# A change to a kernel

A Trainium2 kernel in raw Bass. Each change is traced through the code before it is run; then its result is given, and at the end why.

## The inputs

From the reference program:

~~~python
D_MODEL = 1024
BATCH = 1
SEQ = 1024
DEPTH = 2
DEC_BATCH = 8
DEC_SEQ = 1
PAST_LEN = 1024
PAGE_SIZE = 128
N_MIXERS = 2
N_ATTN_LAYERS = (DEPTH + N_MIXERS - 1) // N_MIXERS
N_RET_LAYERS = DEPTH // N_MIXERS
ATTN_HEAD_DIM = 64
ATTN_HEADS = D_MODEL // ATTN_HEAD_DIM
ATTN_KV_HEADS = 4
WINDOW = 128
ROPE_THETA = 10000.0
RET_KEY_DIM = 256
RET_HEADS = D_MODEL // RET_KEY_DIM
RET_VALUE_DIM = 2 * RET_KEY_DIM
RET_CHUNK = 128
D_FF = 256 * ((8 * D_MODEL // 3 + 255) // 256)
CONV_WIDTH = 3
LN_EPS = 1e-5
GN_EPS = 1e-5
DEEPNORM_ALPHA = (2.0 * DEPTH) ** 0.25
DEEPNORM_BETA = (8.0 * DEPTH) ** -0.25
kernel_name = 'swa_sink_retention_convffn_step'
_drawn_inputs = setup_inputs
def setup_inputs(seed: int = 0) -> dict:
    key = jax.random.key(seed)
    ks = jax.random.split(key, 20)
    def nrm(k, shape, scale):
        return jax.random.normal(k, shape, jnp.float32) * scale
    qkv_dim = (ATTN_HEADS + 2 * ATTN_KV_HEADS) * ATTN_HEAD_DIM
    ret_in_dim = 2 * RET_HEADS * RET_KEY_DIM + 2 * RET_HEADS * RET_VALUE_DIM
    return {
        'x_prompt': nrm(ks[0], (BATCH, SEQ, D_MODEL), 1.0),
        'x_sample': nrm(ks[1], (DEC_BATCH, DEC_SEQ, D_MODEL), 1.0),
        'cache_k_win': nrm(ks[2], (N_ATTN_LAYERS, DEC_BATCH, WINDOW, ATTN_KV_HEADS, ATTN_HEAD_DIM), 1.0),
        'cache_v_win': nrm(ks[3], (N_ATTN_LAYERS, DEC_BATCH, WINDOW, ATTN_KV_HEADS, ATTN_HEAD_DIM), 1.0),
        'state_ret': nrm(ks[4], (N_RET_LAYERS, DEC_BATCH, RET_HEADS, RET_KEY_DIM, RET_VALUE_DIM), 0.1),
        'state_conv': nrm(ks[5], (DEPTH, DEC_BATCH, CONV_WIDTH - 1, D_FF), 1.0),
        'attn_w_qkv': nrm(ks[6], (N_ATTN_LAYERS, D_MODEL, qkv_dim), D_MODEL ** -0.5),
        'attn_sinks': nrm(ks[7], (N_ATTN_LAYERS, ATTN_HEADS), 0.5),
        'attn_w_o': nrm(ks[8], (N_ATTN_LAYERS, ATTN_HEADS * ATTN_HEAD_DIM, D_MODEL), DEEPNORM_BETA * (ATTN_HEADS * ATTN_HEAD_DIM) ** -0.5),
        'ret_w_in': nrm(ks[9], (N_RET_LAYERS, D_MODEL, ret_in_dim), D_MODEL ** -0.5),
        'ret_w_o': nrm(ks[10], (N_RET_LAYERS, RET_HEADS * RET_VALUE_DIM, D_MODEL), DEEPNORM_BETA * (RET_HEADS * RET_VALUE_DIM) ** -0.5),
        'ffn_w_in': nrm(ks[11], (DEPTH, D_MODEL, 2 * D_FF), D_MODEL ** -0.5),
        'ffn_conv_w': nrm(ks[12], (DEPTH, CONV_WIDTH, D_FF), CONV_WIDTH ** -0.5),
        'ffn_conv_b': nrm(ks[13], (DEPTH, D_FF), 0.02),
        'ffn_w_out': nrm(ks[14], (DEPTH, D_FF, D_MODEL), DEEPNORM_BETA * D_FF ** -0.5),
        'ln_mix_g': 1.0 + nrm(ks[15], (DEPTH, D_MODEL), 0.02),
        'ln_mix_b': nrm(ks[16], (DEPTH, D_MODEL), 0.02),
        'ln_ffn_g': 1.0 + nrm(ks[17], (DEPTH, D_MODEL), 0.02),
        'ln_ffn_b': nrm(ks[18], (DEPTH, D_MODEL), 0.02),
    }
def setup_inputs(seed=0):
    import zlib
    import numpy as np
    out = dict(_drawn_inputs(seed))
    spreads = {}
    factors = {'attn_sinks': 46.471, 'ffn_conv_b': 8.0}
    for name, (base, spread) in spreads.items():
        noise = np.random.default_rng([zlib.crc32(name.encode()), seed]).standard_normal(out[name].shape)
        drawn = base * np.exp(spread * noise) if base else spread * noise
        out[name] = __import__('jax').numpy.asarray(drawn.astype(out[name].dtype))
    for name, factor in factors.items():
        out[name] = (out[name] * factor).astype(out[name].dtype)
    return out
~~~

## The kernel

This version passes the check below. Parts that the changes do not touch are left out, as marked.

~~~python
import math
import numpy as np
import concourse.bass as bass
from concourse import mybir
from contextlib import ExitStack
F32 = mybir.dt.float32
F32R = mybir.dt.float32r
ALU = mybir.AluOpType
ACT = mybir.ActivationFunctionType
AXX = mybir.AxisListType.X
P = 128
D = 1024
# ... lines 13 to 16 left out
NCH = 3
# ... lines 18 to 23 left out
RH = 4
# ... lines 25 to 38 left out
NI = RH * NB
# ... lines 40 to 56 left out
def columns(c):
    return slice(c * CH, (c + 1) * CH)
# ... lines 59 to 75 left out
    for ch in range(NCH):
# ... lines 77 to 82 left out
    for ch in range(NCH):
# ... lines 84 to 100 left out
LAST_USE = [max(head_jobs().index(KT * ch + ft) for ch in range(NCH) for ft in (2 * j, 2 * j + 1)) for j in range(4)]
def job_order():
# ... lines 103 to 111 left out
    jobs += [("p", RH - 1, j, ch) for j, ch in last_head_jobs()]
    jobs += [("o", h, q) for h in range(RH - 1) for q in head_jobs()]
# ... lines 114 to 117 left out
def unit_table():
# ... lines 119 to 156 left out
    for i, j in enumerate(LAST_ROWS):
        whole(n + i, (0, 2, 3, 1)[i % 4] if i < 8 else i - 8, J["p", RH - 1, j, NCH - 1])
    n += NT
    s_o = n
    for h in range(RH):
        for j in range(4):
            whole(n + j, j, J["o", h, head_jobs()[LAST_USE[j]]] if h < RH - 1 else J["o3", 0, 2 * KT + 2 * j + 1])
# ... lines 164 to 171 left out
    for _, half, pos, end in UNITS:
# ... lines 173 to 197 left out
def ret_slab(h, j):
    return S_R + BATCH_ROWS.index(j) if h == 0 else S_R + 2 * END_T[RET] + LAST_ROWS.index(j)
# ... lines 200 to 213 left out
FFN_SEMS = {
    "hb0": ("S", "x_in0", 16), "hb1": ("S", "x_in1", 16), "hb2": ("S", "x_in2", 16), "hs_in0": ("S", "x_in3", 16),
    "hs_in1": ("T", "turn_in", 32), "hp0": ("T", "cache_in", 32 * NG), "hp1": ("T", "table_in", 80),
    "xt_raw": ("T", "small", 3 * NB * NG), "xt_hi": ("T", "small2", NB * NG), "xt_lo": ("T", "inv", NB * NG),
# ... lines 218 to 220 left out
    "rt_silu": ("T", "shifted", GH * NB * NG), "back_hi": ("T", "v_in", NB * NG), "back_lo": ("T", "back", (NB + 1) * NG),
# ... lines 222 to 258 left out
def bank_table():
    bank, before, held = {}, {}, {}
    for n, key in enumerate(JOBS):
# ... lines 262 to 277 left out
        elif kind == "p":
            b = 2 + BATCH_ROWS.index(key[2]) if key[1] == 0 else (J[key] - J["p", RH - 1, 4, 0]) % 3
# ... lines 280 to 284 left out
        before[key] = held.get(b)
# ... lines 286 to 290 left out
    h, pair, ch = PAIRS[n]
# ... lines 292 to 296 left out
def fillers():
    out = []
    jobs = [("p", RH - 1, j, ch) for j, ch in last_head_jobs()][LEAD:]
# ... lines 300 to 302 left out
    jobs = [("o", h, q) for h in range(RH - 1) for q in head_jobs()]
# ... lines 304 to 310 left out
FILL = fillers()
def split_plan():
    first = {}
    for key in JOBS:
        if key[0] == "p" and key[1] == RH - 1:
            first.setdefault(S_R + 2 * END_T[RET] + LAST_ROWS.index(key[2]), J[key])
        if key[0] in ("o", "o3"):
            first.setdefault(S_O + 4 * (key[1] if key[0] == "o" else RH - 1) + key[2] % KT // 2, J[key])
    plan, done = {}, U_R + 2 * BATCH + 7 * PAIRS_RET
    for i in range(NI):
        for k in range(1, 5):
            if FILL[i][k]:
                job = J[FILL[i][k][-1]]
                due = sum(d <= job for d in DUE[:U_F1])
                need = sum(first.get(slab, 0) <= job + 4 for slab, _, _, _ in UNITS[:U_F1])
                done = max(done, min(due, max(done + 1, need)))
            plan[i, k] = done
    return plan
PLAN = split_plan()
def planned_slabs(i, k):
    return UNITS[PLAN[i, k] - 1][0] + 1
SAMPLES_BACK = (11, 19, 27, 33)
SAMPLES_PUT = (17, 19, 27, 33)
HEADS_SPLIT = (15, 16, 17, 19, 20, 21, 24, 26, 27, 31, 32, 33)
SEMS = ("w_mean raw_in0 raw_in1 raw_in2 hi_done lo_pool lo_done jobs x_in0 x_in1 x_in2 x_in3 c_in e_in g_in x_hi x_lo yadd "
        "n_sum n_acc n_mean n_half n_cent n_sq n_sum2 n_var n_std n_inv n_scaled n_dx n_px n_x n_hi n_lo y_out "
        "f_in border a_in conv keep silu gate f_out w_sum "
        "p_in prod rot plain out_r0 out_r1 out_p0 out_p1").split()
ATT_SEMS = ("table_in turn_in cache_in rope_t v_in v_fp qk back t_hi t_lo score shifted small small2 expd "
            "inv probs pt pt_in heads heads_hi heads_lo kv_out win_out s_sc s_scc "
            "s_tr s_mx s_ex s_p s_pt s_ptc s_o s_of s_oh s_ol dchain").split()
RET_SEMS = ("m_in dec_in cq0 cq1 cv cg0 cg1 turned q_hi q_lo v_hi v_lo k_hi k_lo inner inn i_hi i_lo kv state out_ "
            "s_hi s_lo stats small root ga back ob o_out o_hi o_lo st_in0 st_in1 st_out0 st_out1 decay outer "
            "x_in x_ing masks rows x_part x_sum xv xv_out vb x_o x_stats x_small x_root x_ga x_back xo xo_hi xo_lo "
            "s_out oin0 oin1 oin2").split()
def own_columns(ch):
    return slice(ch * CH, min((ch + 1) * CH, SEQ))
def sample_place(h):
    return slice(4 * h % KT, 4 * h % KT + 4), slice(SEQ, TOK)
SAMPLE_FREE = (("p", RH - 1, 11, NCH - 1), ("p", RH - 1, 11, NCH - 1), ("o", 0, 23), ("o", 1, 23))
def after(eng, sem, value):
    if value > 0:
        eng.wait_ge(sem, value)
def ln_bank(u):
    return (3, 4) if u == 0 else (6, 7)
LAST_SPLIT = (3, 5)
SUM_TILES = 6
def last_columns(half):
    part = slice(half * CH // 2, (half + 1) * CH // 2)
    return slice(2 * CH + part.start, 2 * CH + part.stop), part
def att_before(g, q):
    same = [r for r in range(q) if att_bank(g, r) == att_bank(g, q)]
    return same[-1] if same else None
def own_first(b):
    return b > 0 and b % KR == 0
# ... lines 366 to 369 left out
def build(nc, A):
    ctx = ExitStack()
    with ctx:
# ... lines 373 to 376 left out
        K.R = {n: ctx.enter_context(nc.semaphore("r_" + n)) for n in RET_SEMS}
# ... lines 378 to 393 left out
        K.xh = sb("xh", [P, KT, TOK], F32R)
        K.xl = sb("xl", [P, KT, TOK], F32R)
# ... lines 396 to 490 left out
        K.ob = sb("r_ob", [P, 4, W])
        K.ga = sb("r_ga", [P, RV])
# ... lines 493 to 545 left out
def unit_source(K, n):
    slab, half, _, _ = UNITS[n]
    part = slice(0, SLAB) if half is None else slice(half * HALF, half * HALF + HALF)
    return K.raw[:, slab % RAW, part]
def unit_hi_lo(K, n):
    _, half, pos, _ = UNITS[n]
    if pos >= 12:
        return K.zh[:, (pos - 12) // 2, :], K.zl[:, (pos - 12) // 2, :]
    part = slice(0, SLAB) if half is None else slice(pos % 2 * HALF, pos % 2 * HALF + HALF)
    return K.wh[:, pos // 2, part], K.wl[:, pos // 2, part]
def x_operand(K, sub, n, k):
    q1, q2, q = (slice(at + sub * TQ, at + (sub + 1) * TQ) for at in (0, TH, 0))
    return ((K.xh[:, k, q1], K.xl[:, k, q1]), (K.xh[:, 4 + k, q1], K.xl[:, 4 + k, q1]), (K.t1h[:, k, q], K.t1l[:, k, q]),
            (K.t2h[:, 0, k, q], K.t2l[:, 0, k, q]), (K.t2h[:, 1, k, q], K.t2l[:, 1, k, q]),
            (K.xh[:, 4 + k, q2], K.xl[:, 4 + k, q2]), (K.xh[:, k, q2], K.xl[:, k, q2]))[n]
def x_sum_place(K, n):
    return ((K.t1h[:, :, :], K.t1l[:, :, :], K.t1r[:, :, :]), (K.t2h[:, 0, :, :], K.t2l[:, 0, :, :], K.t2r[:, 0, :, :]),
            (K.t2h[:, 1, :, :], K.t2l[:, 1, :, :], K.t2r[:, 1, :, :]),
            (K.xh[:, 0:4, TH:TOK], K.xl[:, 0:4, TH:TOK], K.xr[:, :, TH:TOK]))[n]
def turn_places(K, r):
    return (K.turn_a[:, 0, :], K.turn_a[:, 1, :]) if r % 2 == 0 else (K.turn_a[:, 2, :], K.turn_b[:, :])
def quarter(r):
    sub, late = r // 2 % 2, r % 2
    at = late * TH + sub * TQ
    return late, sub, slice(at, at + TQ)
# ... lines 571 to 582 left out
def tensor_engine(pe, K):
    S, T, R, bank = K.S, K.T, K.R, K.bank
    wh, wl, xh, xl, ident = K.wh, K.wl, K.xh, K.xl, K.ident
    def tile(s, k):
        hi, lo = unit_hi_lo(K, UNIT_OF_SLAB[s])
        kk = slice(k * P, (k + 1) * P)
# ... lines 589 to 593 left out
    def up_job(key, s, ch):
        free(key)
        c = columns(ch)
        accumulate(pe, bank[BANK[key]][:, 0:CH], [(*tile(s, k), xh[:, k, c], xl[:, k, c]) for k in range(KT)])\
            .then_inc(S["jobs"], 1)
    def up_half(key, s, ch, half):
# ... lines 600 to 602 left out
        for k in range(4 * half, 4 * half + 4):
            ah, al = tile(s, k)
            pe.matmul(out, ah, xh[:, k, c], start=(k == 0), stop=False)
            pe.matmul(out, ah, xl[:, k, c], start=False, stop=False)
            mm = pe.matmul(out, al, xh[:, k, c], start=False, stop=(k == KT - 1))
# ... lines 608 to 632 left out
    def attention(g):
# ... lines 634 to 638 left out
        def project(b):
# ... lines 640 to 651 left out
            t = slice(b * W, b * W + m)
            terms = []
            for k in range(KT):
                kk = slice(k * P, (k + 1) * P)
                terms.append((xh[:, k, t], xl[:, k, t], wh[:, 0:3, kk], wl[:, 0:3, kk]))
            accumulate(pe, o, terms).then_inc(S["jobs"], 1)
        def turn(b):
# ... lines 659 to 671 left out
            t.then_inc(T["back"], 1)
        def scores(b):
# ... lines 674 to 680 left out
            for j in range(2):
                q = slice(W * j, W * j + W)
                passes = ((K.a_qh, K.a_kh), (K.a_qh, K.a_kl), (K.a_ql, K.a_kh))
                for n_pass, (qs, ks) in enumerate(passes):
                    for odd in range(2):
                        r = slice(HD * odd, HD * odd + HD)
# ... lines 687 to 692 left out
        def turn_probs(b):
# ... lines 694 to 696 left out
            for t in range(0 if b else 1, 2):
                for h in range(GH):
                    for half in range(2):
                        r, at = slice(HD * half, HD * half + HD), HD * (GH * t + h)
                        mm = pe.transpose(bank[5 + half][:, at:at + HD], K.a_prob[r, b % 2, h, t * W:(t + 1) * W], ident[r, r])
            mm.then_inc(T["pt"], 1)
        def values(b):
            pe.wait_ge(T["pt_in"], NB * g + b + 1)
            if b >= 1:
                pe.wait_ge(T["heads_lo"], NB * g + b)
# ... lines 707 to 713 left out
        def sample_scores():
# ... lines 715 to 717 left out
            for i in range(NS // 2):
                for half in range(2):
                    r, b = slice(HD * half, HD * half + HD), NS // 2 * half + i
# ... lines 721 to 735 left out
        def sample_values():
            pe.wait_ge(T["s_ptc"], 2 * g + 2)
            pe.matmul(bank[2][0:HD, 0:32], K.a_vs[:, :], K.a_pn[:, :], start=True, stop=False)
            for b in range(NS):
                mm = pe.matmul(bank[2][0:HD, b:32:NS], K.a_vc[:, b, :], K.a_spt[:, b:32:NS], start=False, stop=(b == NS - 1))
            mm.then_inc(T["s_o"], 1)
        def down(q0, q1):
            for q in range(q0, q1):
# ... lines 744 to 747 left out
                if ft == 0:
                    pe.wait_ge(T["heads_lo"], NB * g + min(NB, ((ch + 1) * CH - 1) // W + 1))
# ... lines 750 to 758 left out
                c, f = columns(ch), slice(ft * P, (ft + 1) * P)
# ... lines 760 to 775 left out
        if last:
# ... lines 777 to 794 left out
            sample_values()
# ... lines 796 to 813 left out
        sample_values()
# ... lines 815 to 820 left out
    def product(L, t, sub, n):
# ... lines 822 to 834 left out
        for k in range(4):
            kk = slice(k * P, (k + 1) * P)
# ... lines 837 to 866 left out
        for ch in (1, 2):
# ... lines 868 to 877 left out
        ch, ft = divmod(q, KT)
# ... lines 879 to 939 left out
    def ret_half(key, half):
        _, h, j, ch = key
        if half == 0 and ch == 0:
            wait_slab(pe, S, ret_slab(h, j))
        if key == ("p", RH - 1, 4, 1):
# ... lines 945 to 965 left out
        for ch in (1, 2):
# ... lines 967 to 977 left out
    def ret_pairs(u):
        ret_batch(u)
        for t in range(BATCH, END_T[RET]):
            for sub, n in pair_order(RET, t):
                product(RET, t, sub, n)
        def lead(n0, n1):
            for j, ch in last_head_jobs()[n0:n1]:
                for half in range(2):
                    ret_half(("p", RH - 1, j, ch), half)
        lead(0, LEAD - 1)
        m = 4 * pair_index(RET, END_T[RET])
        for sub in range(2):
            pe.wait_ge(S[f"comb{sub}"], START[f"comb{sub}"] + m)
            pe.wait_ge(S[f"copied{sub}"], START[f"copied{sub}"] + m)
        turn(0)
        lead(LEAD - 1, LEAD)
    def ret_out(key):
        h = key[1] if key[0] == "o" else RH - 1
        ch, ft = divmod(key[2], KT)
        s = S_O + 4 * h + ft // 2
        if ch == 0 and ft % 2 == 0:
            wait_slab(pe, S, s)
        if ft == 0:
            pe.wait_ge(R["o_lo"], 2 * (NCH * h + ch) + 2)
            if ch == NCH - 1:
                pe.wait_ge(R["xo_lo"], h + 1)
        if key == ("o3", 0, 12):
            pe.wait_ge(R["state"], 2 * NI)
        free(key)
        c, out, terms = columns(ch), bank[BANK[key]][:, 0:CH], []
        for k in range(4):
            f = slice((2 * k + ft % 2) * P, (2 * k + ft % 2 + 1) * P)
            x = (4 * h + k) % KT
            w_hi, w_lo = unit_hi_lo(K, UNIT_OF_SLAB[s])
            terms.append((w_hi[:, f], w_lo[:, f], xh[:, x, c], xl[:, x, c]))
        accumulate(pe, out, terms).then_inc(S["jobs"], 1)
    def fill(i, s):
        if i < MIXED:
            if s < 4:
                ret_half(FILL[i][s // 2 * 2 + 1][0], s % 2)
            return
        for key in FILL[i][s]:
            ret_out(key)
    turned, inner_bank, kvB, uB, xB = bank[3], bank[4], bank[5], bank[6], bank[7]
    def turn(i):
# ... lines 1023 to 1025 left out
        after(pe, R["ob"], i - 1)
# ... lines 1027 to 1042 left out
    def back(i):
        pe.wait_ge(R["ga"], i + 1)
        if i + 1 < NI:
            pe.wait_ge(R["v_lo"], i + 2)
        for j in range(4):
            mm = pe.transpose(turned[:, j * W:(j + 1) * W], K.ga[:, j * W:(j + 1) * W], ident[:, :])
        mm.then_inc(R["back"], 1)
    def update(i, j):
# ... lines 1051 to 1053 left out
        kk = slice(j * W, (j + 1) * W)
        accumulate(pe, kvB[:, :], [(K.kdh[:, kk], K.kdl[:, kk], K.vh[:, :], K.vl[:, :])]).then_inc(R["kv"], 1)
    def rows(h):
        pe.wait_ge(R["x_in"], 16 * h + 16)
        after(pe, R["ob"], NB * h)
# ... lines 1059 to 1061 left out
    def output(i):
        n = i % NB
        pe.wait_ge(R["i_lo"], i + 1)
        after(pe, R["ga"], i)
        terms = [(K.ih[:, :], K.il[:, :], K.vh[:, :], K.vl[:, :])]
        if n:
            pe.wait_ge(R["q_lo"], i + 1)
            pe.wait_ge(R["s_lo"], rows_of_state(i))
            terms += [(K.qkh[:, j, :], K.qkl[:, j, :], K.sh[:, j, :], K.sl[:, j, :]) for j in range(2)]
        accumulate(pe, uB[:, :], terms).then_inc(R["out_"], 1)
    def sample_out(i):
        h, b = divmod(i, NB)
        pe.wait_ge(R["masks"], h + 1)
        pe.wait_ge(R["outer"], 2 * i + 2)
        if b == 0:
            after(pe, R["x_sum"], h)
        for half in range(2):
            c = slice(half * RV // 2, (half + 1) * RV // 2)
            for j in range(2):
                at = 32 * (2 * half + j)
                mm = pe.matmul(xB[at:at + NS, c], K.qm[:, j, b, :], K.s0[:, i % 2, j, c], start=(b == 0), stop=(b == NS - 1))
        mm.then_inc(R["x_o"], 1)
    def sample_back(h):
        pe.wait_ge(R["x_ga"], h + 1)
        pe.wait_ge(R["ob"], min(NB * (h + 1) + 3, NI))
        after(pe, R["v_lo"], min(NB * (h + 1) + 4, NI))
        for j in range(4):
            mm = pe.transpose(turned[:, j * NS:(j + 1) * NS], K.xv[:, j * W:(j + 1) * W], ident[0:NS, 0:NS])
        mm.then_inc(R["x_back"], 1)
    def period(i):
# ... lines 1092 to 1097 stand in the diff
            back(i - 1)
        if live:
            update(i, 0)
        fill(i, 1)
        if live:
            update(i, 1)
            if n == 0:
                rows(h)
        if i in SAMPLES_BACK:
            sample_back(SAMPLES_BACK.index(i))
        fill(i, 2)
        if live:
            output(i)
# ... lines 1111 to 1118 stand in the diff
    ffn(0, 0)
    ret_pairs(3)
    for i in range(NI + 2):
        period(i)
    last_chunks(lambda q: ret_out(("o3", 0, q)), 6)
    ffn(1, 6)
def scalar_engine(act, K):
    A, S, T, R, bank = K.A, K.S, K.T, K.R, K.bank
    xh, y = K.xh, K.y
    split = [0]
    def split_hi(n):
        slab = UNITS[n][0]
        source, (hi, _) = unit_source(K, n), unit_hi_lo(K, n)
        if sums_before(n):
            act.wait_ge(S["w_sum"], sums_before(n))
        else:
            act.wait_ge(S[f"raw_in{slab % RAW}"], 16 * (slab // RAW) + 16)
        after(act, S["jobs"], DUE[n])
# ... lines 1137 to 1167 left out
    def root(u):
# ... lines 1169 to 1171 left out
    def normal(u, half, n0=0, n1=4):
# ... lines 1173 to 1178 left out
        if L < LN_1FFN:
            act.wait_ge(S["n_x"], 2 * u + half + 1)
            act.activation(xh[:, 4 * half:4 * half + 4, c], y[:, 4 * half:4 * half + 4, c], ACT.Copy).then_inc(S["n_hi"], 1)
# ... lines 1182 to 1201 left out
    def x_hi(n):
        at, to = PIECES[n]
        act.wait_ge(S[f"x_in{n}"], 16)
        act.activation(xh[:, :, at:to], y[:, :, at:to], ACT.Copy).then_inc(S["x_hi"], 1)
    def attention(g):
# ... lines 1207 to 1218 left out
        def t_hi(b):
            act.wait_ge(T["back"], (NB + 1) * g + b + 1)
# ... lines 1221 to 1224 left out
        def exps(b):
            act.wait_ge(T["small"], 3 * (NB * g + b) + 3)
# ... lines 1227 to 1242 left out
        def heads_hi(b):
# ... lines 1244 to 1246 left out
            for h in range(2):
                r = slice(HD * h, HD * h + HD)
# ... lines 1249 to 1279 left out
        if last:
# ... lines 1281 to 1287 left out
            root(0)
# ... lines 1289 to 1339 left out
        b, ch = divmod(n, NCH)
# ... lines 1341 to 1382 left out
    def ffn(L, u):
# ... lines 1384 to 1386 left out
        if L == 0:
            a_in(L, 0, 0)
            root(u + 1)
        else:
            root(u + 1)
# ... lines 1392 to 1398 left out
        root(u + 2)
# ... lines 1400 to 1429 left out
    def last_chunks(u):
        squares(u)
        root(u)
# ... lines 1433 to 1436 left out
        h, pair, ch = PAIRS[n]
# ... lines 1438 to 1464 left out
    def ret_batch(u):
# ... lines 1466 to 1468 left out
        root(u + 1)
# ... lines 1470 to 1478 left out
        root(u + 2)
# ... lines 1480 to 1498 left out
    def ret_pair(t):
# ... lines 1500 to 1525 left out
        act.activation(xh[:, 0:4, TH:TOK], y[:, 0:4, TH:TOK], ACT.Copy).then_inc(S["back_hi"], 1)
        ret_silu(t)
        split_next(1)
    def ret_pairs(u):
# ... lines 1530 to 1534 left out
        for j, ch in last_head_jobs()[:LEAD]:
            project(RH - 1, j, ch)
# ... lines 1537 to 1554 left out
    def gated_out(i):
        act.wait_ge(R["ob"], i + 1)
        act.dma_start(o_rows(A["scr_o"], i), K.ob[:, :, :]).then_inc(R["o_out"], 16)
    def heads_hi(n):
        h, ch = divmod(n, NCH)
        act.wait_ge(R[f"oin{ch}"], 16 * (h + 1))
        for half in range(2):
            k, c = slice(4 * h % KT + 2 * half, 4 * h % KT + 2 * half + 2), own_columns(ch)
            act.activation(xh[:, k, c], K.xl[:, k, c].bitcast(F32), ACT.Copy).then_inc(R["o_hi"], 1)
# ... lines 1564 to 1566 left out
    def decay(i):
        h = i // NB
        act.wait_ge(R[f"st_in{i % 2}"], 16 * (i // 2) + 16)
        act.activation(K.s0[:, i % 2, :, :], K.s0[:, i % 2, :, :], ACT.Copy, scale=K.dec[:, h % 2, W + 4:W + 5])\
            .then_inc(R["decay"], 1)
    def sample_rows(h):
        act.wait_ge(R["rows"], h + 1)
        act.activation(K.xv[:, :], bank[3][0:NS, :], ACT.Copy).then_inc(R["xv"], 1)
        act.wait_ge(R["xv"], h + 1)
        act.dma_start(A["scr_v"][h], K.xv[:, :]).then_inc(R["xv_out"], 16)
    def sample_state_out(i):
        h, b = divmod(i, NB)
        act.wait_ge(R["outer"], 2 * i + 2)
        act.dma_start(A["state_s"][b, h], K.s0[:, i % 2, :, :]).then_inc(R[f"st_out{i % 2}"], 16)
    def heads_root(i):
        act.wait_ge(R["small"], 3 * i + 1)
        act.activation(K.st[:, 3:4], K.st[:, 2:3], ACT.Sqrt).then_inc(R["root"], 1)
    def sample_parts(h):
        c0, c1 = slice(0, RV // 2), slice(RV // 2, RV)
        act.wait_ge(R["x_o"], NB * (h + 1))
        act.wait_ge(R["xv_out"], 16 * min(h + 2, RH))
# ... lines 1588 to 1594 left out
    def sample_put(h):
# ... lines 1596 to 1598 left out
        act.activation(xh[:, k, c], K.xo[:, :, :], ACT.Copy).then_inc(R["xo_hi"], 1)
    def state_hi(i):
        act.wait_ge(R["state"], 2 * i + 2)
        act.wait_ge(R["out_"], i + 1)
        act.activation(K.sh[:, :, :], K.state[i // NB][:, :, :], ACT.Copy).then_inc(R["s_hi"], 1)
    def state_out(h):
        act.wait_ge(R["state"], 2 * NB * (h + 1))
        act.dma_start(A["state_p"][h], K.state[h][:, :, :]).then_inc(R["s_out"], 16)
    def fill(jobs):
        for key in jobs:
            if key[0] == "p":
                project(*key[1:])
    def period(i):
        h, n = divmod(i, NB)
        live = i < NI
        fill(FILL[i][0])
        if live:
            inner_hi(i)
        if 1 <= i <= NI:
            gated_out(i - 1)
        if n == 1 and h:
            sample_parts(h - 1)
# ... lines 1621 to 1630 stand in the diff
            split_planned(i, 1)
# ... lines 1632 to 1639 stand in the diff
            sample_put(SAMPLES_PUT.index(i))
        if i == HEADS_SPLIT[-1]:
            heads_hi(len(HEADS_SPLIT) - 1)
        if live and n == NB - 1:
            state_out(h)
        if i + 1 < NI:
            queries_hi(i + 1)
        if live:
            heads_root(i)
        if i + 1 < NI:
            values_hi(i + 1)
        if live and n < NB - 1:
            state_hi(i)
# ... lines 1653 to 1658 stand in the diff
        if i < NI:
            split_planned(i, 4)
        elif FILL[i][4]:
            split_upto(J[FILL[i][4][-1]], U_F1)
        if i == NI + 1:
            split_upto(J[FILL[i][3][-1]], U_F1 + 2)
    act.wait_ge(S["e_in"], 1)
    act.activation(K.warm[:, :], K.eps[:, :], ACT.Copy)
    x_hi(0)
    split_next(3)
    x_hi(1)
    for g in range(NG):
        attention(g)
    squares(1)
    ffn(0, 0)
    last_chunks(3)
    ret_pairs(3)
    queries_hi(0)
    values_hi(0)
# ... lines 1678 to 1684 left out
    root(10)
# ... lines 1686 to 1696 left out
def vector_engine(dve, K):
    S, T, R, bank = K.S, K.T, K.R, K.bank
    xh, xl, y, ident = K.xh, K.xl, K.y, K.ident
    split = [0]
    def split_lo(n):
        dve.wait_ge(S["hi_done"], n + 1)
        source, (hi, lo) = unit_source(K, n), unit_hi_lo(K, n)
        if n >= U_LAST:
            i = n - U_LAST
            dve.scalar_tensor_tensor(lo, source, K.wm[:, i:i + 1], hi.bitcast(F32), ALU.add, ALU.subtract).then_inc(S["lo_done"], 1)
            return
        dve.tensor_tensor(lo, source, hi.bitcast(F32), ALU.subtract).then_inc(S["lo_done"], 1)
# ... lines 1709 to 1722 left out
        ch, ft = divmod(key[-1], KT)
# ... lines 1724 to 1732 left out
    def centre(u):
        c = columns(u % NCH)
        dve.wait_ge(S["n_mean"], u + 1)
        dve.tensor_tensor(y[:, :, c], y[:, :, c], every(bank[ln_bank(u)[0]][:, 0:CH]), ALU.subtract).then_inc(S["n_cent"], 1)
# ... lines 1737 to 1746 left out
    def scale(u, halves=range(2)):
        b, c = bank[ln_bank(u)[1]], columns(u % NCH)
        dve.wait_ge(S["n_inv"], u + 1)
        for half in halves:
            k = slice(4 * half, 4 * half + 4)
            dve.tensor_tensor(y[:, k, c], y[:, k, c], b[:, 0:CH].rearrange("p (a n) -> p a n", a=1).to_broadcast([P, 4, CH]),
                              ALU.mult).then_inc(S["n_scaled"], 1)
    def normal_lo(u, halves=range(2)):
        c = columns(u % NCH)
        for half in halves:
            k = slice(4 * half, 4 * half + 4)
            dve.wait_ge(S["n_hi"], 2 * u + half + 1)
            dve.tensor_tensor(xl[:, k, c], y[:, k, c], xh[:, k, c].bitcast(F32), ALU.subtract).then_inc(S["n_lo"], 1)
    def x_lo(n):
        at, to = PIECES[n]
        dve.wait_ge(S["x_hi"], n + 1)
        dve.tensor_tensor(xl[:, :, at:to], y[:, :, at:to], xh[:, :, at:to].bitcast(F32), ALU.subtract).then_inc(S["x_lo"], 1)
    def attention(g):
# ... lines 1765 to 1781 left out
        def t_lo(b):
            if b < NB:
                dve.wait_ge(T["t_hi"], 2 * (NB * g + b) + 2)
                dve.tensor_tensor(K.a_ql[:, :], bank[2][:, 0:256], K.a_qh[:, :].bitcast(F32), ALU.subtract).then_inc(T["t_lo"], 1)
                kk = slice(b % KR * W, (b % KR + 1) * W)
                dve.tensor_tensor(K.a_kl[:, kk], bank[2][:, 256:384], K.a_kh[:, kk].bitcast(F32), ALU.subtract)\
                   .then_inc(T["t_lo"], 1)
            else:
                dve.wait_ge(T["back"], (NB + 1) * (g + 1))
# ... lines 1791 to 1794 left out
        def shift(b):
# ... lines 1796 to 1808 left out
            dve.tensor_tensor(st[:, 1, :], st[:, 0, :], sk, ALU.max).then_inc(T["small"], 1)
            dve.wait_ge(T["small"], 3 * (NB * g + b) + 1)
            dve.tensor_scalar(st[:, 2, :], st[:, 1, :], -1.0, None, ALU.mult).then_inc(T["small"], 1)
            dve.tensor_tensor(st[:, 3, :], sk, st[:, 1, :], ALU.subtract).then_inc(T["small"], 1)
# ... lines 1813 to 1818 left out
        def heads_lo(b):
            dve.wait_ge(T["heads_hi"], NB * g + b + 1)
            for h in range(2):
                r = slice(HD * h, HD * h + HD)
                a = dve.tensor_tensor(K.a_ol[r, :, b * W:(b + 1) * W],
                                      bank[7][r, 0:2 * W].rearrange("p (j n) -> p j n", j=2),
                                      K.a_oh[r, :, b * W:(b + 1) * W].bitcast(F32), ALU.subtract)
            a.then_inc(T["heads_lo"], 1)
        def sample_copy():
            dve.wait_ge(T["s_sc"], g + 1)
            for half in range(2):
                hb = slice(NS // 2 * half, NS // 2 * half + NS // 2)
# ... lines 1831 to 1836 left out
        def sample_shift():
# ... lines 1838 to 1844 left out
            dve.tensor_tensor(sst[:, 3:4], skc, sst[:, 1:2], ALU.subtract).then_inc(T["s_mx"], 1)
# ... lines 1846 to 1859 left out
        def sample_heads_split():
# ... lines 1861 to 1863 left out
            dve.tensor_tensor(K.a_ol[:, :, SEQ:TOK], K.a_of[:, :, :], K.a_oh[:, :, SEQ:TOK].bitcast(F32), ALU.subtract)\
# ... lines 1865 to 1873 left out
        for t in range(NB + 1):
# ... lines 1875 to 1887 left out
            if t >= 4:
                heads_lo(t - 4)
            if last and t == NB - 1:
                add_y(0, 4)
        if last:
# ... lines 1893 to 1895 left out
            heads_lo(NB - 3)
# ... lines 1897 to 1904 left out
            heads_lo(NB - 2)
# ... lines 1906 to 1910 left out
            heads_lo(NB - 1)
# ... lines 1912 to 1928 left out
        heads_lo(NB - 3)
# ... lines 1930 to 1934 left out
        heads_lo(NB - 2)
# ... lines 1936 to 1939 left out
        heads_lo(NB - 1)
# ... lines 1941 to 1976 left out
    def combine(L, t, sub, n):
# ... lines 1978 to 1984 left out
        dve.tensor_tensor(out, x, out, ALU.add if n < 3 else ALU.subtract).then_inc(S[f"comb{sub}"], 1)
# ... lines 1986 to 2011 left out
    def xt_raw(L, n):
        one, two = slice(0, TH), slice(TH, TOK)
# ... lines 2014 to 2016 left out
        if n == 0 and L == 1:
            dve.wait_ge(R["s_out"], 16 * RH)
            dve.wait_ge(R["st_out0"], 16 * NI // 2)
            dve.wait_ge(R["st_out1"], 16 * NI // 2)
# ... lines 2021 to 2026 left out
        dve.tensor_tensor(out, a, b, ALU.subtract).then_inc(S["xt_raw"], 1)
    def xt_lo(L, n):
# ... lines 2029 to 2032 left out
        dve.tensor_tensor(lo, raw, hi.bitcast(F32), ALU.subtract).then_inc(S["xt_lo"], 1)
    def h_lo(L, n):
        b, ch = divmod(n, NCH)
# ... lines 2036 to 2038 left out
        dve.tensor_tensor(lo, h_staged(K, n), hi.bitcast(F32), ALU.subtract).then_inc(S["hd_lo"], 1)
# ... lines 2040 to 2083 left out
    def ffn(L, u):
# ... lines 2085 to 2124 left out
        for b in range(N_DOWN - 1):
            mean_free = L == 1 and b == N_DOWN - 2
            next_lo = (11, 14, 21) if b == 0 else (2, 4, 8)
            for q in range(24):
                add(("dn", L, b, q))
                if q in next_lo:
                    h_lo(L, NCH * (b + 1) + next_lo.index(q))
# ... lines 2132 to 2171 left out
        h, pair, ch = PAIRS[n]
# ... lines 2173 to 2225 left out
    def ret_pair(t):
# ... lines 2227 to 2254 left out
        dve.tensor_tensor(xl[:, 0:4, TH:TOK], y[:, 0:4, TH:TOK], xh[:, 0:4, TH:TOK].bitcast(F32), ALU.subtract)\
# ... lines 2256 to 2265 left out
    def rows(i):
# ... lines 2267 to 2270 left out
        dve.tensor_tensor(K.vl[:, :], bank[3][:, :], K.vh[:, :].bitcast(F32), ALU.subtract).then_inc(R["v_lo"], 1)
        dve.wait_ge(R["k_hi"], i + 1)
        dve.scalar_tensor_tensor(K.kdl[:, :], bank[4][:, 0:RK], K.dec[:, h % 2, W:W + 1], K.kdh[:, :].bitcast(F32),
                                 ALU.mult, ALU.subtract).then_inc(R["k_lo"], 1)
# ... lines 2275 to 2277 left out
    def inner_lo(i):
        dve.wait_ge(R["i_hi"], i + 1)
        dve.tensor_tensor(K.il[:, :], K.inn[:, :], K.ih[:, :].bitcast(F32), ALU.subtract).then_inc(R["i_lo"], 1)
    def gated(i):
        dve.wait_ge(R["back"], i + 1)
        dve.wait_ge(R[f"cg{i % 2}"], 16 * (i // 2) + 16)
        after(dve, R["o_out"], 16 * i)
        dve.tensor_tensor(K.ob[:, :, :], bank[3][:, :].rearrange("p (a n) -> p a n", a=4), K.cxg[:, i % 2, :, :], ALU.mult)\
           .then_inc(R["ob"], 1)
    def update(i, j):
        h, n = divmod(i, NB)
        dve.wait_ge(R["kv"], 2 * i + j + 1)
        after(dve, R["s_lo"], rows_of_state(i))
# ... lines 2291 to 2296 left out
    def outer(i):
        dve.wait_ge(R["decay"], i + 1)
        dve.wait_ge(R["vb"], 16 * i + 16)
        for j in range(2):
            dve.scalar_tensor_tensor(K.s0[:, i % 2, j, :], K.vb[:, :], K.k16[:, j, i % NB:i % NB + 1], K.s0[:, i % 2, j, :],
                                     ALU.mult, ALU.add).then_inc(R["outer"], 1)
# ... lines 2303 to 2311 left out
    def norm(i):
        d = K.dec[:, i // NB % 2, :]
        dve.wait_ge(R["out_"], i + 1)
        dve.bn_stats(K.st6[:, :], bank[6][:, :]).then_inc(R["stats"], 1)
        dve.wait_ge(R["stats"], 2 * i + 1)
        dve.bn_aggr(K.st[:, 0:2], K.st6[:, :]).then_inc(R["stats"], 1)
        dve.wait_ge(R["stats"], 2 * i + 2)
        dve.tensor_scalar(K.st[:, 2:3], K.st[:, 1:2], d[:, W + 1:W + 2], EPS, ALU.mult, ALU.add).then_inc(R["small"], 1)
    def norm_rest(i):
        d = K.dec[:, i // NB % 2, :]
        dve.wait_ge(R["root"], i + 1)
        dve.reciprocal(K.st[:, 4:5], K.st[:, 3:4]).then_inc(R["small"], 1)
        dve.wait_ge(R["small"], 3 * i + 2)
        dve.tensor_scalar(K.st[:, 5:6], K.st[:, 4:5], d[:, W + 2:W + 3], None, ALU.mult).then_inc(R["small"], 1)
        dve.wait_ge(R["small"], 3 * i + 3)
        after(dve, R["back"], i)
        dve.tensor_scalar(K.ga[:, :], bank[6][:, :], K.st[:, 0:1], K.st[:, 5:6], ALU.subtract, ALU.mult).then_inc(R["ga"], 1)
    def sample_sums(h):
        c0, c1 = slice(0, RV // 2), slice(RV // 2, RV)
# ... lines 2331 to 2334 left out
        dve.wait_ge(R["x_sum"], h + 1)
        dve.bn_stats(K.xst6[:, :], K.xu[:, :]).then_inc(R["x_stats"], 1)
        dve.wait_ge(R["x_stats"], 2 * h + 1)
        dve.bn_aggr(K.xst[:, 0:2], K.xst6[:, :]).then_inc(R["x_stats"], 1)
        dve.wait_ge(R["x_stats"], 2 * h + 2)
        dve.tensor_scalar(K.xst[:, 2:3], K.xst[:, 1:2], EPS, None, ALU.add).then_inc(R["x_small"], 1)
    def sample_norm_rest(h):
        dve.wait_ge(R["x_root"], h + 1)
        dve.reciprocal(K.xst[:, 4:5], K.xst[:, 3:4]).then_inc(R["x_small"], 1)
        dve.wait_ge(R["x_small"], 2 * h + 2)
        dve.tensor_scalar(K.xv[:, :], K.xu[:, :], K.xst[:, 0:1], K.xst[:, 4:5], ALU.subtract, ALU.mult)\
           .then_inc(R["x_ga"], 1)
    def sample_gated(h):
        dve.wait_ge(R["x_back"], h + 1)
        dve.wait_ge(R["x_ing"], 16 * h + 16)
        after(dve, R["xo_lo"], h)
        dve.tensor_tensor(K.xo[:, :, :], bank[3][:, 0:4 * NS].rearrange("p (a n) -> p a n", a=4), K.xs[:, h % 2, 8:12, :],
                          ALU.mult).then_inc(R["xo"], 1)
    def sample_put(h):
# ... lines 2354 to 2359 stand in the diff
                project(*key[1:])
            else:
                add(key)
# ... lines 2363 to 2372 stand in the diff
            gated(i - 1)
        if live:
            update(i, 0)
            inner_lo(i)
        if i == NI + 1:
            sample_norm_rest(RH - 1)
        fill(FILL[i][1])
        if live:
            update(i, 1)
        if n == 1 and live:
            if h:
                sample_sums(h - 1)
            masks(h)
        if n == 2 and h and live:
            sample_norm(h - 1)
        if i < NI:
# ... lines 2389 to 2409 stand in the diff
        if i < NI:
            split_planned(i, 3)
        fill(FILL[i][4])
        if i < NI:
            split_planned(i, 4)
        elif FILL[i][4]:
            split_upto(J[FILL[i][4][-1]], U_F1)
        if i == NI + 1:
            split_upto(J[FILL[i][3][-1]], U_F1 + 2)
    x_lo(0)
    for s in range(3):
        split_lo(s)
    x_lo(1)
    split[0] = 27
    dve.wait_ge(T["turn_in"], 32)
    for g in range(NG):
        attention(g)
    ffn(0, 0)
    ret_pairs(3)
# ... lines 2429 to 2451 left out
    for half in range(2):
# ... lines 2453 to 2457 left out
        for k in (slice(0, 4), slice(4, 8)):
# ... lines 2459 to 2466 left out
def pool_engine(pool, K):
    S, T, R = K.S, K.T, K.R
    def split_lo(n):
        source, (hi, lo) = unit_source(K, n), unit_hi_lo(K, n)
        pool.wait_ge(S["hi_done"], n + 1)
        pool.tensor_tensor(lo, source, hi.bitcast(F32), ALU.subtract).then_inc(S["lo_pool"], 1)
    def attention(g):
        def key(q):
            return "ao", g, q
        def add_rope(b):
            m = P if b < NB else NS
            pool.wait_ge(T["rope_t"], (NB + 1) * g + b + 1)
            after(pool, T["back"], (NB + 1) * g + max(b - 1, 0))
# ... lines 2480 to 2534 left out
        for ch in range(NCH):
            sums(key, u, ch, 1, KT)
    def weight_sums(L, t):
        m = 4 * pair_index(L, t)
        a, g = (K.raw[:, UNITS[pair_unit(L, t, i)][0] % RAW, :] for i in (0, 2))
        one, two = slice(0, HALF), slice(HALF, SLAB)
# ... lines 2541 to 2543 left out
        pool.tensor_tensor(g[:, one], a[:, one], g[:, one], ALU.subtract).then_inc(S["w_sum"], 1)
        pool.wait_ge(S["w_sum"], m + 2)
        pool.tensor_tensor(a[:, one], g[:, two], a[:, one], ALU.subtract).then_inc(S["w_sum"], 1)
        pool.wait_ge(S["w_sum"], m + 3)
        pool.tensor_tensor(a[:, two], a[:, two], a[:, one], ALU.subtract).then_inc(S["w_sum"], 1)
# ... lines 2549 to 2558 left out
    def ret_turn(t):
# ... lines 2560 to 2562 left out
        for piece in range(4):
# ... lines 2564 to 2567 left out
            pool.tensor_tensor(a[:, c], a[:, c], even, ALU.subtract).then_inc(S["rt_sum"], 1)
# ... lines 2569 to 2576 left out
    def rotate(n):
        pool.wait_ge(S["prod"], 4 * n + 4)
        after(pool, S[f"out_r{n % 2}"], 16 * (n // 2))
        pool.tensor_tensor(K.rot[:, n % 2, 0, :], K.prod[:, 0, :], K.prod[:, 1, :], ALU.subtract).then_inc(S["rot"], 1)
        pool.tensor_tensor(K.rot[:, n % 2, 1, :], K.prod[:, 2, :], K.prod[:, 3, :], ALU.add).then_inc(S["rot"], 1)
    rotated = [0]
    def fill(jobs):
        for key in jobs:
            if key[0] == "p" and key[2] in (1, 3):
                rotate(rotated[0])
                rotated[0] += 1
    def queries_lo(i):
        pool.wait_ge(R["q_hi"], i + 1)
        pool.tensor_tensor(K.qkl[:, :, :], K.cxq[:, i % 2, 0:2, :], K.qkh[:, :, :].bitcast(F32), ALU.subtract).then_inc(R["q_lo"], 1)
    def state_lo(i):
        pool.wait_ge(R["s_hi"], rows_of_state(i) + 1)
        pool.tensor_tensor(K.sl[:, :, :], K.state[i // NB][:, :, :], K.sh[:, :, :].bitcast(F32), ALU.subtract).then_inc(R["s_lo"], 1)
    def heads_lo(n):
        h, ch = divmod(n, NCH)
        for half in range(2):
            k, c = slice(4 * h % KT + 2 * half, 4 * h % KT + 2 * half + 2), own_columns(ch)
            x = K.xl[:, k, c]
            pool.wait_ge(R["o_hi"], 2 * n + half + 1)
            pool.tensor_tensor(x, x.bitcast(F32), K.xh[:, k, c].bitcast(F32), ALU.subtract).then_inc(R["o_lo"], 1)
    def period(i):
        n = i % NB
        fill(FILL[i][0])
        if i in HEADS_SPLIT[:-1]:
            heads_lo(HEADS_SPLIT.index(i))
        fill(FILL[i][1] + FILL[i][2])
        if i + 1 < NI:
# ... lines 2608 to 2615 stand in the diff
        attention(g)
    split_lo(25)
    split_lo(26)
    ffn(0)
    all_sums(lambda q: ("fin", 0, q), 3)
    for n in range(U_R + 2, U_R + 7):
        split_lo(n)
    ret_pairs()
    queries_lo(0)
    for i in range(NI + 2):
        period(i)
    all_sums(lambda q: ("o3", 0, q), 6)
    border(1)
    for n in range(U_F1 + 2, U_F1 + 7):
        split_lo(n)
    ffn(1)
    pool.wait_ge(S["n_mean"], 12)
    n = (KT - 1) * 12
    for ft in range(1, SUM_TILES):
# ... lines 2635 to 2651 left out
def sync_engine(sp, K):
    A, S, T, R = K.A, K.S, K.T, K.R
# ... lines 2654 to 2677 left out
        b, ch = divmod(n, NCH)
# ... lines 2679 to 2693 left out
        for ch in range(NCH):
# ... lines 2695 to 2756 left out
    def queries(i):
        h, n = divmod(i, NB)
        if n == 0 and h < RH - 1:
# ... lines 2760 to 2766 left out
    def values(i):
        h, n = divmod(i, NB)
        if n == 0 and 0 < h < RH - 1:
# ... lines 2770 to 2778 left out
    def gates(i):
        h, n = divmod(i, NB)
        if n == 0 and h < RH - 1:
# ... lines 2782 to 2785 left out
        after(sp, R["ob"], i - 1)
# ... lines 2787 to 2790 left out
    def decays(h):
        after(sp, R["ga"], NB * (h - 1))
        after(sp, R["decay"], NB * (h - 1))
        sp.dma_start(K.dec[:, h % 2, :], A["dec"][h]).then_inc(R["dec_in"], 16)
    def sample_state(i):
        h, b = divmod(i, NB)
        after(sp, R["x_o"], i - 1)
        after(sp, R[f"st_out{i % 2}"], 16 * (i // 2))
        sp.dma_start(K.s0[:, i % 2, :, :], A["state_in"][b, h]).then_inc(R[f"st_in{i % 2}"], 16)
    def sample_values(i):
        h, b = divmod(i, NB)
        if b == 0:
            sp.wait_ge(R["xv_out"], 16 * h + 16)
        after(sp, R["outer"], 2 * i)
        sp.dma_start(K.vb[:, :], A["scr_v"][h, b:b + 1, :].to_broadcast([P, RV])).then_inc(R["vb"], 16)
    def heads(h, ch):
        c, k = own_columns(ch), 4 * h % KT
        sp.dma_start(K.xl[:, k:k + 4, c].bitcast(F32), A["scr_o"][4 * h:4 * h + 4].rearrange("a p n -> p a n")[:, :, c])\
          .then_inc(R[f"oin{ch}"], 16)
    def heads_written(i):
        sp.wait_ge(R["o_out"], 16 * i)
    def heads_landed(ch, n):
        sp.wait_ge(R[f"oin{ch}"], 16 * n)
    def period(i):
        h, n = divmod(i, NB)
        live = i < NI
        if i == 16:
            sp.wait_ge(S["jobs"], J["p", 3, 11, 2])
            heads(0, 2)
        if 1 <= i <= NI:
            slabs_to(planned_slabs(i - 1, 4) + RAW)
        elif i:
# ... lines 2823 to 2828 stand in the diff
            heads(0, 0)
        if n == 3 and h + 1 < RH:
            decays(h + 1)
        if i < NI:
            slabs_to(planned_slabs(i, 1) + RAW)
        elif FILL[i][1]:
            slabs_to(min(due_by(J[FILL[i][1][-1]]), S_F1) + RAW)
        if i in (18, 19, 20):
            heads_written(16)
            heads_landed(i - 18, 1)
            heads(1, i - 18)
        if i == 23:
            heads_written(16 + 3)
            sp.wait_ge(S["jobs"], J["o", 0, 23])
            heads_landed(0, 2)
            heads(2, 0)
        if i == 25:
            heads_written(16 + 6)
            heads_landed(1, 2)
            heads(2, 1)
        if i == 26:
            heads_written(24)
            heads_landed(2, 2)
            heads(2, 2)
        if i == 30:
            heads_written(24 + 3)
            sp.wait_ge(S["jobs"], J["o", 1, 23])
            heads_landed(0, 3)
            heads(3, 0)
        if i == 31:
            heads_written(24 + 6)
            heads_landed(1, 3)
            heads(3, 1)
        if i == 33:
# ... lines 2863 to 2872 stand in the diff
        if i + 2 < NI:
            queries(i + 2)
            values(i + 2)
    def piece(n):
        at, to = PIECES[n]
        sp.dma_start(K.y[:, :, at:to], A["x"][:, :, at:to]).then_inc(S[f"x_in{n}"], 16)
    def table(n, t, sem):
        sp.dma_start(t[tuple([slice(None)] * len(t.shape))], A[n]).then_inc(sem, 16)
    piece(0)
    slabs_to(3)
    sp.dma_start(K.ident[:, :], A["ident"]).then_inc(S["c_in"], 16)
    table("cosT", K.cosT, T["turn_in"])
    table("sinT", K.sinT, T["turn_in"])
    for n in range(1, len(PIECES)):
        piece(n)
    for n, t in (("mask", K.mask), ("sinkb", K.sinkb), ("sinkc", K.sinkc), ("same", K.same)):
        table(n, t, T["table_in"])
    sp.dma_start(K.ones[:, :], A["ones"]).then_inc(T["table_in"], 16)
    for g in range(NG):
# ... lines 2892 to 2906 left out
    sample_state(0)
# ... lines 2908 to 2917 left out
    for half in range(2):
        sp.wait_ge(S["n_x"], 19 + half)
        y_out(slice(4 * half, 4 * half + 4), columns(0))
    for half in range(2):
        sp.wait_ge(S["n_x"], 21 + half)
        y_out(slice(4 * half, 4 * half + 4), columns(1))
    sp.wait_ge(S["n_x"], 23)
    y_out(slice(0, KT), last_columns(0)[0])
    sp.wait_ge(S["n_x"], 24)
    sp.wait_ge(S["n_dx"], 1)
    y_out(slice(0, LAST_SPLIT[1]), last_columns(1)[0])
    sp.wait_ge(S["n_px"], 1)
    y_out(slice(LAST_SPLIT[1], KT), last_columns(1)[0])
    sp.wait_ge(S["y_out"], 16 * 7)
    sp.wait_ge(T["win_out"], 32)
def tables():
    f = np.float32
    pos = np.concatenate([np.arange(SEQ), np.full(NS, SEQ)]).astype(f)
    half = HD // 2
# ... lines 2937 to 2949 left out
    dec = np.zeros((RH, P, W + 5), f)
    for h in range(RH):
# ... lines 2952 to 2967 left out
def kernel(**inputs):
# ... lines 2969 to 2999 left out
    def ret_rows(h, j):
# ... lines 3001 to 3003 left out
        return up_slabs(rin, (2 * D + (j // 4 - 1) * RH * RV + h * RV + j % 4 * P,))
# ... lines 3005 to 3008 left out
    for j in LAST_ROWS:
        slabs += ret_rows(RH - 1, j)
    for h in range(RH):
# ... lines 3012 to 3018 left out
    ins = {
# ... lines 3020 to 3028 left out
        "state_in": a["state_ret"][0].reshape(NS, RH, P, 2, RV),
# ... lines 3030 to 3036 left out
    outs = {
        "y": (P, KT, TOK), "kwin_p": (W, NG, HD), "vwin_p": (W, NG, HD), "kwin_s": (NS, W, NG, HD),
        "vwin_s": (NS, W, NG, HD), "state_p": (RH, P, 2, RV), "state_s": (NS, RH, P, 2, RV),
# ... lines 3040 to 3044 left out
    A["scr"] = nc.dram_tensor("scratch_qkvg", (12 * RH, P, TOK), F32, kind="Internal").ap()
    A["scr_h"] = nc.dram_tensor("scratch_h", (2 * FT, P, TOK), F32, kind="Internal").ap()
    A["scr_v"] = nc.dram_tensor("scratch_rows", (RH, NS, RV), F32, kind="Internal").ap()
# ... lines 3048 to 3054 left out
    return (np.ascontiguousarray(yt[:SEQ])[None], np.ascontiguousarray(yt[SEQ:])[:, None],
            r["kwin_p"][None, None], r["vwin_p"][None, None],
            r["state_p"].reshape(1, 1, RH, RK, RV),
            np.ascontiguousarray(rows[:, None, 0:2]),
            r["kwin_s"][None], r["vwin_s"][None],
            r["state_s"].reshape(1, NS, RH, RK, RV),
            np.stack([past, rows[:, 2:]], axis=2))
~~~

## The check

Each version is built for the chip and then run in the instruction-level simulator with its race detector on. The run must end, and the outputs must be finite and agree with the reference within bounds. A version can fail by a data race, a semaphore race, a deadlock, NaN or inf, wrong values, a read of memory that it has not written, or a refusal by the build. The simulator fills memory that was never written with NaN and refuses most reads of bytes that still belong to an earlier tile.

## Change 1, to the kernel above

~~~diff
--- before.py
+++ after.py
@@ -1092,6 +1092,8 @@
         h, n = divmod(i, NB)
         live = i < NI
         fill(i, 0)
+        if 2 <= i:
+            sample_out(i - 2)
         if live:
             inner(i)
         if 1 <= i <= NI:
@@ -1111,8 +1113,6 @@
         if i + 1 < NI:
             turn(i + 1)
         fill(i, 3)
-        if 1 <= i <= NI:
-            sample_out(i - 1)
         fill(i, 4)
     for g in range(NG):
         attention(g)
@@ -1621,10 +1621,8 @@
         if i == NI + 1:
             sample_root(RH - 1)
         fill(FILL[i][1])
-        if live:
-            decay(i)
-            if n == 0:
-                sample_rows(h)
+        if live and n == 0:
+            sample_rows(h)
         if i in HEADS_SPLIT[:-1]:
             heads_hi(HEADS_SPLIT.index(i))
         if i < NI:
@@ -1632,8 +1630,6 @@
         elif FILL[i][1]:
             split_upto(J[FILL[i][1][-1]], U_F1)
         fill(FILL[i][2])
-        if 1 <= i <= NI:
-            sample_state_out(i - 1)
         if n == 2 and h and live:
             sample_root(h - 1)
         if i in SAMPLES_PUT:
@@ -1653,6 +1649,10 @@
         if MIXED <= i < NI:
             split_planned(i, 2)
         fill(FILL[i][3])
+        if 1 <= i <= NI:
+            sample_state_out(i - 1)
+        if live:
+            decay(i)
         if i < NI:
             split_planned(i, 3)
         fill(FILL[i][4])
@@ -2354,6 +2354,12 @@
         dve.wait_ge(R["xo_hi"], h + 1)
         k, c = sample_place(h)
         dve.tensor_tensor(xl[:, k, c], K.xo[:, :, :], xh[:, k, c].bitcast(F32), ALU.subtract).then_inc(R["xo_lo"], 1)
+    def last_heads_lo():
+        n = NCH * RH - 1
+        for half in range(2):
+            k, c = slice(4 + 2 * half, 6 + 2 * half), own_columns(NCH - 1)
+            dve.wait_ge(R["o_hi"], 2 * n + half + 1)
+            dve.tensor_tensor(xl[:, k, c], xl[:, k, c].bitcast(F32), xh[:, k, c].bitcast(F32), ALU.subtract).then_inc(R["o_lo"], 1)
     def fill(jobs):
         for key in jobs:
             if key[0] == "p":
@@ -2363,10 +2369,10 @@
     def period(i):
         h, n = divmod(i, NB)
         live = i < NI
+        fill(FILL[i][0])
         if i == NI + 1:
             sample_sums(RH - 1)
             sample_norm(RH - 1)
-        fill(FILL[i][0])
         if live:
             decayed(i)
         if 1 <= i <= NI:
@@ -2389,21 +2395,23 @@
             split_planned(i, 1)
         elif FILL[i][1]:
             split_upto(J[FILL[i][1][-1]], U_F1)
-        if 1 <= i <= NI:
-            outer(i - 1)
+        if i in SAMPLES_BACK:
+            sample_gated(SAMPLES_BACK.index(i))
         fill(FILL[i][2])
         if n == 2 and h and live:
             sample_norm_rest(h - 1)
-        if i in SAMPLES_BACK:
-            sample_gated(SAMPLES_BACK.index(i))
         if live:
             norm(i)
         if i in SAMPLES_PUT:
             sample_put(SAMPLES_PUT.index(i))
+        if i == NI + 1:
+            last_heads_lo()
         if live:
             norm_rest(i)
         if i + 1 < NI:
             rows(i + 1)
+        if 1 <= i <= NI:
+            outer(i - 1)
         if MIXED <= i < NI:
             split_planned(i, 2)
         fill(FILL[i][3])
@@ -2608,8 +2616,6 @@
             queries_lo(i + 1)
         if i < NI and n < NB - 1:
             state_lo(i)
-        if i == HEADS_SPLIT[-1]:
-            heads_lo(len(HEADS_SPLIT) - 1)
         fill(FILL[i][3] + FILL[i][4])
     pool.memset(K.eps[:, :], EPS).then_inc(S["e_in"], 1)
     for g in range(NG):
@@ -2823,6 +2829,8 @@
             slabs_to(min(due_by(J[(FILL[i - 1][4] or FILL[i - 1][3])[-1]]), S_F1) + RAW)
         if live:
             gates(i)
+        if 1 <= i <= NI:
+            sample_values(i - 1)
         if i == 14:
             heads_written(8)
             sp.wait_ge(S["jobs"], J["p", 3, 11, 0])
@@ -2863,10 +2871,8 @@
             heads_written(NI)
             heads_landed(2, 3)
             heads(3, 2)
-        if i + 1 < NI:
-            sample_state(i + 1)
-        if live:
-            sample_values(i)
+        if 1 <= i < NI:
+            sample_state(i)
         if i == 15:
             sp.wait_ge(S["jobs"], J["p", 3, 11, 1])
             heads(0, 1)
~~~

### Trace

1. The hunks in order.
   - PE `period`: `sample_out(i - 1)` after `fill(i, 3)` becomes `sample_out(i - 2)` after `fill(i, 0)` (bank 7, `s0`, `qm`, semaphore `x_o`).
   - ACT: `sample_state_out(i - 1)` and `decay(i)` move after `fill(FILL[i][3])` (`s0`, `st_out`, `decay`). `sample_rows` keeps its place.
   - DVE: new `last_heads_lo` (`xl`, `xh`, waits `o_hi`, increments `o_lo`).
   - DVE: `fill(FILL[i][0])` goes ahead of `sample_sums(RH - 1)`. `sample_gated` goes ahead of `fill(FILL[i][2])`. `outer(i - 1)` goes after `rows(i + 1)`.
   - Pool: the last `heads_lo(11)` is removed.
   - SP: `sample_values(i - 1)` goes early in period i. `sample_state(i)` replaces `sample_state(i + 1)`.

2. Trip counts. PE runs `sample_out` for i = 2..33, so 0..31. SP values run for i = 1..32, so 0..31. States are 0 beforehand, then 1..31. `outer` and `sample_state_out` cover 0..31, and `decay` covers 0..31. Each index occurs once.

3. Is a slot of `s0` overwritten while still read? Trip i = 2: `sample_state(2)` writes `s0[:, 0]`. It waits `x_o >= 1`, which is `sample_out(0)`, issued at the head of PE period 2, and `st_out0 >= 16`, which is `sample_state_out(0)` from ACT period 1. Trip 31: `x_o >= 30`, which is `sample_out(29)` in PE period 31, and `st_out1 >= 240`, the fifteenth store, of state 29. Both readers are covered by `after(sp, R["x_o"], i - 1)` and the `st_out` wait.

4. Can the new order form a cycle? Middle trip i = 9. SP loads values 8 after `xv_out >= 32` (ACT period 8) and `outer >= 16` (`outer(7)`, DVE period 8). PE `sample_out(7)` needs `outer >= 16`, also period 8. ACT `sample_parts(0)` needs `x_o >= 8`, incremented by that `sample_out(7)`, which PE issues ahead of `inner(9)`. SP `sample_state(9)` needs `x_o >= 8` as well. ACT `decay(9)` needs that load. DVE `outer(8)` needs `decay >= 9` from ACT period 8. ACT `sample_state_out(8)` then needs `outer >= 18` from DVE period 9. Every edge points back or to an earlier place in the same period.

5. First trips. Period 0: ACT does `decay(0)` on the preloaded state. Period 1: SP values 0 waits `xv_out >= 16`, from `sample_rows(0)` in ACT period 0. `outer(0)` follows, and PE `sample_out(0)` in period 2 needs `masks >= 1` from DVE period 1.

6. Does `sample_out` at a head boundary collide on `qm` or bank 7? `sample_out(7)` now runs in period 9, where DVE calls `masks(1)`. The body of `masks` is left out. `sample_sums(0)` is called first in that branch; its waits are left out. `sample_parts(0)` on ACT does wait `x_o >= 8`. Bank 7 restarts at `sample_out(8)`, guarded by `after(pe, R["x_sum"], h)`. No fault is shown by the printed lines.

7. `dec` reuse: `decays(h + 1)` at period 8h+3 waits `decay >= 8h`, so the last decay with the old table, `decay(8h - 1)`, has finished.

8. Period 33 on DVE and PE. PE does `fill(33, 0)` and then `sample_out(31)`. DVE now empties that fill before `sample_sums(3)`, so the PE fill cannot be held up by a DVE blocked on `x_o = 32`. `sample_norm_rest(3)` precedes PE `sample_back(3)`, and `sample_gated(3)` follows it on both sides of `fill(33, 2)`. Another of its waits, `xo_lo >= 3`, was met at period 27. At period 19, `sample_gated(1)` needs `xo_lo >= 1`, from `sample_put(0)` at 17.

9. `last_heads_lo` itself. n = 11, rows 4:6 and 6:8, columns 688.. if CH is 344 (CH is left out), the same places as Pool's `heads_lo(11)`: `4 * 3 % 8 = 4`. It waits `o_hi >= 23` and `24`, given by ACT `heads_hi(11)` in period 33 after `sample_put(3)`. The operands are SBUF tensors over the same partitions, legal on VectorE. The values are the same.

10. Who increments `o_lo` now? Pool's `heads_lo(0..10)` gives 22 increments and DVE gives 2. The waiter is PE: `pe.wait_ge(R["o_lo"], 2 * (NCH * h + ch) + 2)`. For head 3 that is 20, 22 and 24 at ch 0, 1, 2. Before the change one engine made all 24 increments in order, so 22 meant that block 10 was split. Are Pool's increments 21 and 22 ordered before DVE's two?

11. Following the chain behind DVE's increments. DVE waits `o_hi >= 23`. ACT's `heads_hi(11)` waits only `oin2 >= 64`. That DMA, `heads(3, 2)` on SP at i = 33, waits `heads_written(NI)` and `heads_landed(2, 3)`. None names `o_lo`. `heads_hi` on ACT does not wait on Pool's `heads_lo(10)` either. Pool runs `heads_lo(9)` at period 31 and `heads_lo(10)` at 32. Its later output needed by others would be `queries_lo` and `state_lo`, whose last calls are in period 30.

12. Could PE carry the order? DVE in period 33 follows PE jobs from `FILL`, which holds last-head "p" jobs, "o" jobs with h in `range(RH - 1)` and the "o3" jobs 0 to 7. The "o" jobs of head 2 wait at most `2 * (6 + 2) + 2 = 18`. The "o3" jobs 0 to 7 wait at most for 20, and the rest are issued in `last_chunks`, after all periods. So DVE inherits at most Pool's increment 20. Increments 21 and 22 are unordered with DVE's two.

13. Consequence. With Pool at 20 and both DVE increments made, `o_lo` reads 22 and PE's ch 1 wait passes while `xl` rows 4..7 of chunk 1 still hold the unsplit values, or are being written by Pool. The Trainium skill's architecture overview states that engines run in parallel and synchronise only through semaphores, so Pool's period 32 need not precede DVE's period 33. Left-out waits, such as those in ACT `sample_put`, could only close this by naming `o_lo` or something after it; the printed ones do not.

14. Weighing. The state pipeline closes through its waits. The open point is `o_lo`, counted by two unordered engines and waited on at intermediate values by PE. In actual timing Pool is likely to be well ahead, so the values would probably be right, and the ambiguous wait would be what the race detector reports, with the overlap on `xl` as its follow-on. The forecast is a semaphore race on `o_lo`.

Verdict before the run: it fails with a semaphore race (chance of passing: 14 in 100).

### Result

The version failed with a semaphore race.

~~~text
SemaphoreRace: DVE (I-33328) increments semaphore 220:r_o_lo from 22 to 23 and is not ordered after PE (I-17364)'s wait for it >= 22, which can be met by Pool (I-35896) (incremented it to 21), Pool (I-35898) (incremented it to 22) and also by Pool (I-35896) (incremented it to 21) and this update: on hardware the wait may pass after either.
~~~

## Trying a fix

Steps 10 to 13 found it: PE's wait for `r_o_lo` >= 22 can count Pool's 21 and DVE's 22 to 23 update instead of Pool's 22. DVE must follow Pool's 22 increments; a wait for `2 * n` in `last_heads_lo` keeps the move and also covers PE's wait for 20.

~~~diff
--- before.py
+++ after.py
@@ -2357,4 +2357,5 @@
     def last_heads_lo():
         n = NCH * RH - 1
+        dve.wait_ge(R["o_lo"], 2 * n)
         for half in range(2):
             k, c = slice(4 + 2 * half, 6 + 2 * half), own_columns(NCH - 1)
~~~

With n = 11 the wait is for 22, all given by Pool's `heads_lo(0)` to `heads_lo(10)`. Both DVE increments then follow every increment that PE's waits for 20 and 22 count, and 24 needs all of them. Pool issues `heads_lo(10)` in period 32 after ACT's matching `heads_hi(10)`, so no cycle shows. The remaining risk is a second race in the moved state steps, likely one on `qm` in left-out `masks`. Chance of passing: 88 in 100.

The patched version passed the check.

The run confirms that the added wait removes the reported ambiguity without a deadlock; the patched version was not run on a chip. "DVE must follow Pool's 22 increments" holds only while both engines count on `o_lo`: a semaphore of its own for DVE would also do, if PE waited on it for block 11 and waited on `o_lo` only up to 22. The wait gives up the overlap of DVE's last split with Pool's `heads_lo(10)`, but keeps the move. The moved state steps passed too, though no run tested them alone.

## Why change 1 failed

The deciding rule: an increment that a wait did not count is safe when it is ordered after the wait, or after the increments that the wait counted. The message asks for the first; the patch supplies the second. Before the change, Pool's queue order over all 24 increments protected these lines. A chip could be harmed: PE could read half of block 10 unsplit. That outcome was not run.

The trace in hindsight. Step 10 decided it, by asking whether Pool's last increments come before DVE's. Steps 11 and 12 then looked for an order and found none for increments 21 and 22.

Step 8 words one order badly: `sample_back(3)` on PE and `sample_gated(3)` on DVE each come before `fill(33, 2)` of their engine, not on both sides of it.

The message names only the wait for 22. The patched version lacks the early pass at 22, and with it the overlap on `xl`.

Step 6 rested on left-out waits of `sample_sums` and `masks`, and step 13 partly on those of `sample_put`. The patched version keeps the moved state steps and passed, so no race or deadlock is reported there.

To carry over. When part of a counted sequence of increments moves to another engine, check every intermediate value that a consumer waits for: unless each increment that the wait does not count is ordered after the wait, or after the increments that it counts, the value no longer tells which block is finished.
